# A change to a kernel

A Trainium2 kernel in raw Bass. Each change is traced through the code before it is run; then its result is given, and at the end why.

## The inputs

From the reference program:

~~~python
D_MODEL = 1024
BATCH = 1
SEQ = 1024
DEPTH = 1
HEAD_DIM = 64
SSM_WIDTH = 3 * D_MODEL // 8
FFT_WIDTH = D_MODEL // 4
ATT_WIDTH = D_MODEL - SSM_WIDTH - FFT_WIDTH
SSM_GROUP = 16
SSM_GROUPS = SSM_WIDTH // SSM_GROUP
SSM_STATE = 64
FFT_HEADS = FFT_WIDTH // HEAD_DIM
N_Q_HEADS = ATT_WIDTH // HEAD_DIM
N_KV_HEADS = 2
GQA_GROUP = N_Q_HEADS // N_KV_HEADS
KV_WIDTH = N_KV_HEADS * HEAD_DIM
IN_WIDTH = SSM_WIDTH + FFT_WIDTH + ATT_WIDTH + 2 * KV_WIDTH
WINDOW = 128
BLOCK = 128
KV_SPAN = 3 * BLOCK
D_FF = ((8 * D_MODEL // 3 + 255) // 256) * 256
DT_MIN = 1e-3
DT_MAX = 1e-1
RMS_EPS = 1e-6
NEG_INF = -1e30
PLE_DIM = 256
A_Q_HEADS = 8
A_KV_HEADS = 2
A_GROUP = A_Q_HEADS // A_KV_HEADS
A_WINDOW = 128
B_HEADS = 8
B_PATTERNS = ((128, 1), (512, 4), (2048, 16))
N_HEADS_TOTAL = A_Q_HEADS + B_HEADS
A_Q = A_Q_HEADS * HEAD_DIM
A_KV = A_KV_HEADS * HEAD_DIM
B_W = B_HEADS * HEAD_DIM
D_IN = A_Q + 2 * A_KV + 3 * B_W
D_MIX = A_Q + B_W
D_FF_2 = 2816
NUM_BUCKETS = 32
def setup_inputs(seed=0):
    out = dict(first_inputs(seed))
    for name, value in second_inputs(seed + 1).items():
        if name != "x":
            out[name + "_2"] = value
    return out
def setup_inputs(seed=0):
    import zlib
    import numpy as np
    out = dict(_drawn_inputs(seed))
    spreads = {}
    factors = {'b_ada': 2.981,
     'lam_re': 64.0,
     'log_dt': 24.352,
     'conv_b': 8.0,
     'ffn1_post_g_2': 3.534,
     'sinks_2': 8.0,
     'ffn2_pre_g_2': 3.091,
     'ffn2_post_g_2': 4.49,
     'ple_pre_g_2': 23.616,
     'lam_im': 8.0,
     'b_re': 8.0,
     'b_im': 8.0,
     'c_re': 8.0,
     'c_im': 8.0,
     'ple_post_g_2': 3.883}
    for name, (base, spread) in spreads.items():
        noise = np.random.default_rng([zlib.crc32(name.encode()), seed]).standard_normal(out[name].shape)
        drawn = base * np.exp(spread * noise) if base else spread * noise
        out[name] = __import__('jax').numpy.asarray(drawn.astype(out[name].dtype))
    for name, factor in factors.items():
        out[name] = (out[name] * factor).astype(out[name].dtype)
    return out
~~~

## The kernel

This version passes the check below. Parts that the changes do not touch are left out, as marked.

~~~python
import itertools
from contextlib import ExitStack
import concourse.bass as bass
from concourse import mybir
F32, F32R = mybir.dt.float32, mybir.dt.float32r
ACT, ALU, AX = mybir.ActivationFunctionType, mybir.AluOpType, mybir.AxisListType
P = 128
KB = 1024
SBUF0 = 16512
SEQ, D, HD = 1024, 1024, 64
KT = D // P
TT = SEQ // P
FF = 2816
FT = FF // P
# ... lines 15 to 21 left out
W_B, W_A = 1152, 384
ds = bass.ds
def repeat(e, n, u, body):
    turns = n // u
    if turns > 1:
        with e.Fori(0, turns) as i:
            for j in range(u):
                body(i * u + j, j, i)
    else:
        for j in range(turns * u):
            body(j, j, 0)
    for j in range(turns * u, n):
        body(j, j % u, j // u)
# ... lines 35 to 60 left out
def build(nc, t, out, last=6):
    ctx = ExitStack()
    with ctx:
# ... lines 64 to 66 left out
        def S(name):
            if name not in sems:
                sems[name] = ctx.enter_context(nc.semaphore(name))
            return sems[name]
# ... lines 71 to 103 left out
        aT = at("aT", [P, 2, FT, 512], F32, 0)
# ... lines 105 to 134 left out
        G_UP = [seg("up0", "pair", cols(t["w_up"]), FT)]
        G_DN = [[seg("dn0", "rows", rows(t["w_down"][0]), FT // 2) for _ in range(2)]]
        G_UP += [seg("up1", "pair", cols(t["ffn1_w_gu_2"]), FT)]
        G_DN += [[seg("dn1", "rows", rows(t["ffn1_w_down_2"][0]), FT // 2) for _ in range(2)]]
        G_Z2 = seg("z2", "cols", cols(t["w_in_2"]), 9)
        G_OUT2 = [seg("out2", "rows", rows(t["w_out_2"][0]), 4) for _ in range(2)]
        G_UP += [seg("up2", "pair", cols(t["ffn2_w_gu_2"]), FT)]
        G_DN += [[seg("dn2", "rows", rows(t["ffn2_w_down_2"][0]), FT // 2) for _ in range(2)]]
# ... lines 143 to 169 left out
        def stream_load(e, first, end):
            for _, kind, ap, n, g0 in segs:
                lo, hi = max(first, g0), min(end, g0 + n)
                if lo < hi:
                    repeat(e, hi - lo, NBUF, lambda i, j, turn: load_chunk(
                        e, kind, ap, i + (lo - g0), i + lo, (lo + j) % NBUF))
        def stream_split(e, first, end):
            def body(i, j, turn, g0, n, both=True):
                b = (g0 + j) % NBUF
                if both:
                    wait_alone(e, S(f"w_loaded{b}"), turn * 32 + 32 * ((g0 + j) // NBUF + 1), S("idc"))
# ... lines 181 to 187 left out
            if first <= G_DFT < end:
                stream_split(e, first, G_DFT)
                repeat(e, min(end, G_GLU) - G_DFT, NBUF, lambda i, j, turn: body(i, j, turn, G_DFT, 2048, False))
# ... lines 191 to 195 left out
            if first < end:
                repeat(e, end - first, NBUF, lambda i, j, turn: body(i, j, turn, first, 2048))
# ... lines 198 to 696 left out
        def down_pe(e, p):
            for grp in range(2):
                g0 = NG_G[p][grp]
                s0 = DN_S[p] + grp * 11
                def chunk(g, m, j0, first, end):
                    b = (s0 + j0) % 3
                    e.wait_ge(S("a_split"), s0 + 1 + m)
                    lhs = lambda kk, i: (a_hi[b][:, kk, i * P:(i + 1) * P], a_lo[b][:, kk, i * P:(i + 1) * P])
                    rows_chunk_pe(e, g, (g0 + j0) % NBUF, lhs, ("n_tmp", p * 8) if grp else ("f_out", freed), first, end, p)
                freed = [1 + FT * (F_OF[p] + 1)] * 2 + [2 + FT * (F_OF[p] + 1)] * 2
                chunk(g0, 0, 0, True, False)
                repeat(e, 9, 3, lambda i, j, turn: chunk(i + (g0 + 1), i + 1, 1 + j, False, False))
                chunk(g0 + 10, 10, 10, False, True)
        DN_S = {1: 0, 2: 22, 4: 44}
        def split_a(e, p, grp, m, j0, act):
            s0 = DN_S[p] + grp * 11
            b = (s0 + j0) % 3
            src = aT[:, grp].rearrange("p (m k) n -> p m k n", k=2)[:, ds(m, 1), :, :].rearrange("p o k n -> p (o k) n")
            if act:
                g = NG_G[p][grp] + m
                wait_alone(e, S("w_used"), g - 2, S("idc"))
                e.activation(a_hi[b][:], src, ACT.Copy).then_inc(S("a_hi"), 1)
            else:
                e.wait_ge(S("a_hi"), s0 + 1 + m)
                e.tensor_tensor(a_lo[b][:], src, a_hi[b][:].bitcast(F32), ALU.subtract).then_inc(S("a_split"), 1)
        def down_act(e, p):
            post_load_act(e, p)
            e.wait_ge(S("f_out"), 2 + FT * (F_OF[p] + 1))
            repeat(e, 9, 3, lambda i, j, turn: split_a(e, p, 0, i + 2, 2 + j, True))
            for m in range(2):
                split_a(e, p, 1, m, m, True)
            post_load1_act(e, p)
            for T in range(4):
                post_sq_act(e, p, T)
            split_a(e, p, 1, 2, 2, True)
            for T in range(4):
                post_store_act(e, p, T)
                norm_sq_act(e, p + 1, T)
            split_a(e, p, 1, 3, 3, True)
            split_a(e, p, 1, 4, 4, True)
            for T in (0, 2):
                norm_scale_act(e, p + 1, T)
            repeat(e, 6, 3, lambda i, j, turn: split_a(e, p, 1, i + 5, 5 + j, True))
            e.wait_ge(S("a_split"), DN_S[p] + 22)
            tail_act(e, p)
        def down_dve(e, p):
            repeat(e, 9, 3, lambda i, j, turn: split_a(e, p, 0, i + 2, 2 + j, False))
            for m in range(2):
                split_a(e, p, 1, m, m, False)
            for T in range(4):
                post_dve(e, p, T)
            split_a(e, p, 1, 2, 2, False)
            for T in range(4):
                norm_r_dve(e, p + 1, T)
            split_a(e, p, 1, 3, 3, False)
            split_a(e, p, 1, 4, 4, False)
            e.wait_ge(S("m_r"), (p + 1) * 8 + 4)
            for T in (1, 3):
                norm_scale_dve(e, p + 1, T)
            repeat(e, 6, 3, lambda i, j, turn: split_a(e, p, 1, i + 5, 5 + j, False))
            tail_dve(e, p)
        F_OF = {1: 0, 2: 1, 4: 2}
        P_OF = (1, 2, 4)
        def tail_act(e, p):
            post_sq_act(e, p, 4)
            post_sq_act(e, p, 5)
            norm_out_act(e, p + 1, 0)
            for T in (4, 5):
                post_store_act(e, p, T)
                norm_sq_act(e, p + 1, T)
            post_sq_act(e, p, 6)
            post_sq_act(e, p, 7)
            if p == 4:
                ple_turned_act(e)
            for T in (6, 7):
                post_store_act(e, p, T)
                norm_sq_act(e, p + 1, T)
            for T in (4, 6):
                norm_scale_act(e, p + 1, T)
            norm_out_act(e, p + 1, 1)
        def tail_dve(e, p):
            post_dve(e, p, 4)
            post_dve(e, p, 5)
            norm_out_dve(e, p + 1, 0)
            post_dve(e, p, 6)
            post_dve(e, p, 7)
            if p == 4:
                ple_turned_dve(e)
            for T in range(4, 8):
                norm_r_dve(e, p + 1, T)
            e.wait_ge(S("m_r"), (p + 1) * 8 + TT)
            for T in (5, 7):
                norm_scale_dve(e, p + 1, T)
# ... lines 790 to 797 stand in the diff
            for T in range(4):
                post_store_act(e, p, T)
                norm_sq_act(e, p + 1, T)
            for T in (0, 2):
                norm_scale_act(e, p + 1, T)
            tail_act(e, p)
        def out_dve(e, p):
            for T in range(4):
                post_dve(e, p, T)
            for T in range(4):
                norm_r_dve(e, p + 1, T)
            e.wait_ge(S("m_r"), (p + 1) * 8 + 4)
            for T in (1, 3):
                norm_scale_dve(e, p + 1, T)
            tail_dve(e, p)
        def up_part(e, i, b, o, halves):
            wh, wl = w_view(b, "cols", "hi"), w_view(b, "cols", "lo")
            for m in range(2):
                for k in range(KT):
                    mm = three(e, [PS[:, o + 2 * m + h, :] for h in halves],
                               (wh[:, k, m * P:(m + 1) * P], wl[:, k, m * P:(m + 1) * P]),
                               [pair_of(k, h) for h in halves], k == 0, k == KT - 1)
            return mm
        def up_pe(e, f):
            g0, n = G_UP[f], NORM_OF[f]
            def part(u):
                b, m = (g0 + u // 2) % NBUF, u % 2
                wh, wl = w_view(b, "cols", "hi"), w_view(b, "cols", "lo")
                return lambda k: (wh[:, k, m * P:(m + 1) * P], wl[:, k, m * P:(m + 1) * P])
            first_pe(e, n, [(g0 + u // 2, part(u), "w_used" if u % 2 else None) for u in range(4)])
            def chunk(i, j, turn):
                e.wait_ge(S("w_split"), i + (g0 + 3))
                e.wait_ge(S("f_out"), i + (3 + FT * f))
                up_part(e, i, (g0 + 2 + j) % NBUF, 4 * (j % 2), [0, 1]).then_inc(S("w_used"), 1)
            repeat(e, FT - 2, 6, chunk)
        NORM_OF = [1, 2, 4]
        def up_act(e, f):
            for h in range(2):
                e.wait_ge(S(f"x_st{h}"), 64 * NORM_OF[f])
            def chunk(i, j, turn):
                o = 4 * (j % 2)
                gate, val = PSr[:, o * 512:(o + 2) * 512], PSr[:, (o + 2) * 512:(o + 4) * 512]
                e.wait_ge(S("w_used"), i + (G_UP[f] + 1))
                if isinstance(i, int) and i == FT - 1:
                    for m in range(2):
                        split_a(e, P_OF[f], 0, m, m, True)
                wait_alone(e, S("f_out"), i + (2 + FT * f), S("idc"))
                if f:
                    e.activation(act1[:], gate, ACT.Silu).then_inc(S("f_act"), 1)
                    return
                one = lambda c: vec[:, ds(i + c, 1)]
                e.activation(act1[:], gate, ACT.Identity, scale=one(VC["conv_w"] + 2 * FT), bias=one(VC["conv_b"]))\
                 .then_inc(S("f_act"), 1)
                e.activation(aT[:, :, ds(i, 1), :].rearrange("p h o n -> p h (o n)"), val.rearrange("p (h n) -> p h n", h=2), ACT.Identity,
# ... lines 852 to 858 stand in the diff
                gate, val = PSr[:, o * 512:(o + 2) * 512], PSr[:, (o + 2) * 512:(o + 4) * 512]
                a = aT[:, :, ds(i, 1), :].rearrange("p h o n -> p h (o n)")
                both = lambda v: v.rearrange("p (h n) -> p h n", h=2)
                last_one = isinstance(i, int) and i == FT - 1
                if last_one:
                    split_a(e, P_OF[f], 0, 0, 0, False)
                if f:
                    e.wait_ge(S("f_act"), i + (2 * FT + 1 + FT * (f - 1)))
                    e.tensor_tensor(a, both(act1[:]), both(val), ALU.mult).then_inc(S("f_out"), 1)
                    if last_one:
                        split_a(e, P_OF[f], 0, 1, 1, False)
                    return
                one = lambda tap, c: vec[:, ds(i + (VC["conv_w"] + (2 * tap + c) * FT), 1)]
                tap = lambda dst, src, w: e.scalar_tensor_tensor(dst, src, w, dst, ALU.mult, ALU.add).then_inc(S("f_tap"), 1)
                e.wait_ge(S("f_act"), i * 2 + 1)
                tap(act1[:, 1:], gate[:, 0:SEQ - 1], one(0, 0))
                e.wait_ge(S("f_tap"), i * 6 + 1)
                tap(act1[:, 0:SEQ - 1], gate[:, 1:], one(2, 0))
                e.wait_ge(S("f_act"), i * 2 + 2)
                tap(a[:, 0, 1:], val[:, 0:511], one(0, 1))
                tap(a[:, 1, :], val[:, 511:SEQ - 1], one(0, 1))
                e.wait_ge(S("f_tap"), i * 6 + 4)
                tap(a[:, 0, :], val[:, 1:513], one(2, 1))
                tap(a[:, 1, 0:511], val[:, 513:], one(2, 1))
                if last_one:
                    split_a(e, P_OF[f], 0, 1, 1, False)
                e.wait_ge(S("f_gelu"), i + 1)
                e.wait_ge(S("f_tap"), i * 6 + 6)
                e.tensor_tensor(a, both(act1[:]), a, ALU.mult).then_inc(S("f_out"), 1)
            repeat(e, FT, 6, chunk)
        u_nat = at("u_nat", [P, CH, SSM_W], F32, 32 * KB)
        fT = at("fT", [P, 2, SEQ], F32, 52 * KB)
        zh = [at(f"zh{i}", [P, SEQ], F32R, i * 4 * KB) for i in range(2)]
        zl = [at(f"zl{i}", [P, SEQ], F32R, 8 * KB + i * 4 * KB) for i in range(2)]
        zv = at("zv", [P, SEQ], F32, 16 * KB)
        vbias = at("vbias", [P, 640], F32, 20 * KB)
        Z1 = [(0, "u", 0, P, 0, 0, 0), (0, "u", P, P, 0, 0, 1), (1, "u", 0, P, 0, 0, 2), (1, "f", P, P, 0, 0, 0),
              (2, "f", 0, P, 0, 0, 1), (2, "q", P, P, 0, 0, 0), (3, "q", 0, P, 0, 0, 1), (3, "m", 0, P, 0, 0, 2),
              (3, "q", P, P, 0, 0, 2), (4, "p", 0, P, 0, 0, 0), (4, "k", 0, P, 0, 0, 3), (4, "m", 0, P, 0, 0, 3),
              (4, "p", 0, P, 0, 0, 1), (4, "t", 0, P, 0, 8, 0), (4, "t", 0, P, 0, 8, 1), (4, "v", P, P, 0, 8, 0),
              (4, "t", 0, P, 0, 8, 2), (4, "m", 0, P, 0, 0, 4)]
        u_tr = at("u_tr", [P, 3, SEQ], F32, 16 * KB)
        Z2 = [(0, "q", 0, P, 0, 0, 0), (0, "q", P, P, 0, 0, 1), (1, "q", 0, P, 0, 0, 2), (1, "q", P, P, 0, 0, 3),
              (2, "k", 0, P, 0, 0, 4), (2, "v", P, P, 0, 8, 0)]
        Z2 += [(3 + r // 2, "q" if r < 4 else "k", r % 2 * P, P, 0, 0, 5 + r) for r in range(8)]
        Z2 += [(7 + c, "v", 0, 256, 4 * h, 4, P + 256 * c) for c in range(2) for h in range(2)]
        ZS = [(Z1, G_Z1), (Z2, G_Z2)]
        Z_TO_DRAM = [[w for w, s in enumerate(slots) if s[1] in "qkv"] for slots, _ in ZS]
        def z_slots(z):
            slots, _ = ZS[z]
            own = [[w for w, s in enumerate(slots_) if s[1] not in "mp"] for slots_, _ in ZS]
            last = lambda k, w: max(x for x in own[k] if ZS[k][0][x][0] == ZS[k][0][w][0]) == w
            inner = sum(not last(k, w) for k in range(z) for w in own[k])
            kept = sum(len(Z_TO_DRAM[k]) for k in range(z))
            for w, s in enumerate(slots):
                end = s[1] not in "mp" and last(z, w)
                yield w, s, end, inner, kept
                inner += s[1] not in "mp" and not end
                kept += s[1] in "qkv"
        def z_count(z, w, kinds):
            return sum(1 for k, s in enumerate(ZS[z][0]) if k < w and s[1] in kinds)
        def z_freed(e, z, w):
            kind = ZS[z][0][w][1]
            if kind in "uft":
                e.wait_ge(S("z_uf"), z_count(z, w + 1, "uft"))
            elif kind == "m":
                e.wait_ge(S("mod_v"), 1 + z_count(z, w + 1, "m"))
            elif kind == "p":
                e.wait_ge(S("pw_ev"), z_count(z, w + 1, "p") + 1)
            elif z and kind == "v":
                e.wait_ge(S("z_vs"), z_count(z, w + 1, "v"))
            else:
                e.wait_ge(S("z_lo"), z_count(z, w + 1, "qkv") + (len(Z_TO_DRAM[0]) if z else 0))
        def z_all_freed(e, z):
            for w in range(len(ZS[z][0]) - 4, len(ZS[z][0])):
                z_freed(e, z, w)
        def z_pe(e, z):
            slots, g0 = ZS[z]
            n = 0 if z == 0 else 3
            def part(c, c0, width):
# ... lines 939 to 1158 left out
        def ssm_turns(e, body):
            body(0, 0, 0)
            body(1, 1, 0)
            repeat(e, TURNS - 2, 2, lambda i, j, turn: body(i + 2, j, turn))
        def ssm_act(e):
            e.wait_ge(S("ff_y2"), 4)
            e.dma_start(drow[:], t["d_skip"][0].partition_broadcast(P)).then_inc(S("ss_ld"), 16)
            def turn_(i, j, turn):
# ... lines 1167 to 1210 left out
        def ssm_sp(e):
            def turn_(i, j, turn):
# ... lines 1213 to 1232 left out
        def ssm_pool(e):
# ... lines 1234 to 1245 left out
            def turn_(i, j, turn):
# ... lines 1247 to 1270 left out
        def ssm_pe(e):
            e.wait_ge(S("ff_y2"), 4)
            def turn_(i, j, turn):
# ... lines 1274 to 1333 left out
        def ssm_dve(e):
# ... lines 1335 to 1341 left out
            def turn_(i, j, turn):
# ... lines 1343 to 1382 left out
            for m in range(3):
                e.wait_ge(S("ss_yh"), 2 * m + 2)
                for hf in range(2):
                    e.tensor_tensor(LO(m, hf), yT[:, m, hf * 512:hf * 512 + 512], HI(m, hf).bitcast(F32), ALU.subtract).then_inc(S("ss_yl"), 1)
            e.wait_ge(S("w_used"), G_GLU + 1)
            for m in range(3):
                e.wait_ge(S("gl_s"), m + 1)
                e.tensor_tensor(yT[:, m, :], yT[:, m, :], sig[:, m, :], ALU.mult).then_inc(S("gl_y"), 1)
                e.wait_ge(S("gl_h"), 2 * m + 2)
                for hf in range(2):
                    e.tensor_tensor(LO(m, hf), yT[:, m, hf * 512:hf * 512 + 512], HI(m, hf).bitcast(F32), ALU.subtract).then_inc(S("gl_l"), 1)
        class Head:
            def __init__(self, q_row, k_row, k_ver, v_col, v_ver, row, slot, half, tab, off, width, keys, sink):
                self.q_row, self.k_row, self.k_ver, self.v_col, self.v_ver = q_row, k_row, k_ver, v_col, v_ver
                self.row, self.slot, self.half, self.tab, self.off, self.width = row, slot, half, tab, off, width
                self.keys, self.sink = keys, sink
        class Att:
            def __init__(self, name, z, heads, h0, ch0, width):
                self.name, self.z, self.heads, self.h0, self.ch0 = name, z, heads, h0, ch0
                self.n = len(heads) * TT
                self.qs = 512 if width <= 512 else 1024
                self.units, self.chunks = [], []
                for m in range(self.n):
                    k0, k1 = heads[m // TT].keys(m % TT)
                    q = []
                    for c in range(k0, k1, 4):
                        q.append((len(self.chunks) + len(q), c, min(c + 4, k1)))
                    self.units.append((heads[m // TT], m % TT, k0, k1, q))
                    self.chunks += q
            def unit_end(self, m):
                return self.ch0 + (self.units[m][4][-1][0] + 1 if m >= 0 else 0)
            def group(self, g):
                us = self.units[4 * g:4 * g + 4]
                return us, min(u[2] for u in us), max(u[3] for u in us)
            def last_unit(self, key, ver):
                return max(i for i, h in enumerate(self.heads) if (h.k_ver if key == "k" else h.v_ver) == ver) * TT + TT
        near2 = lambda b: (max(b - 1, 0), min(b + 2, TT))
        near1 = lambda b: (max(b - 1, 0), b + 1)
        causal = lambda b: (0, b + 1)
        att_bi = Att("bi", 0, [Head(h * HD, 384 + h // 3 * HD, h // 3, 0, 0, h // 3 * HD, 5 + h // 2, h % 2, h, P, 3 * P, near2, h)
                               for h in range(6)], 0, 0, 384)
        att_ab = Att("ab", 1, [Head(h * HD, 512 + h // 4 * HD, h // 4, 0, 0, h // 4 * HD, h // 2, h % 2, h, P, 2 * P, near1, 6 + h)
                               for h in range(8)] +
                     [Head(640 + h * HD, 1152 + h * HD, 2 + h, P + h // 2 * P, 1 + h // 2, h % 2 * HD, 4 + h // 2, h % 2, 8 + h,
                           896, SEQ, causal, None) for h in range(8)], 6, len(att_bi.chunks), 1024)
        SCR = R2 + (G_OUT1[0] + 2) % NBUF * 16 * KB
        assert (G_OUT2[0] + 2) % NBUF == (G_OUT1[0] + 2) % NBUF
        class AttMem:
            def __init__(self, s, ph, pl, kbs, q2, kh, kl, tab, v, pr):
                w = 1024 if s.qs == 1024 else 384
                self.ph = at(f"ph_{s.name}", [P, kbs, 512], F32R, ph)
                self.pl = at(f"pl_{s.name}", [P, kbs, 512], F32R, pl)
                self.q2 = [at(f"q2_{s.name}{i}", [P, SEQ], F32R, o) for i, o in enumerate(q2)]
                self.kk = [[at(f"{n}_{s.name}{i}", [P, SEQ], F32R, o) for n, o in (("k2h", kh[i]), ("k2l", kl[i]))] for i in range(2)]
                self.tab = [at(f"tab_{s.name}{i}", [P, w], F32, o) for i, o in enumerate(tab)]
                self.v = [[at(f"{n}_{s.name}{i}", [P, TT, P], F32R, o + k * 4 * KB) for k, n in enumerate(("vvh", "vvl"))]
                          for i, o in enumerate(v)]
                self.pr = [at(f"pr_{s.name}{i}", [P, w], F32, o) for i, o in enumerate((*pr, SCR))]
                self.rr = [at(f"rr_{s.name}{i}", [P, 512], F32, SCR + 4 * KB + i * 2 * KB) for i in range(2)]
                self.t = [at(f"t_{s.name}{i}", [P, 2, 512], F32, SCR + 8 * KB + i * 4 * KB) for i in range(2)]
        k_ = lambda *v: [int(x * KB) for x in v]
        mem_bi = AttMem(att_bi, 44 * KB, 0, 5, k_(24, 28), k_(32, 18), k_(36, 40), k_(57, 58.5), k_(10), k_(54, 55.5))
        mem_ab = AttMem(att_ab, 0, 16 * KB, 8, k_(32, 36), k_(40, 44), k_(48, 52), k_(56, 60), k_(64, 72), k_(80, 84))
        sk = at("sk", [P, 14], F32, R3 + 7328)
        ast = at("ast", [P, 4, 8], F32, R3 + 7392)
        NM, DEN, ES, RD = range(4)
        oh_b = at("oh_b", [BUCKETS + 1, W_B], F32, 60 * KB)
        oh_a = at("oh_a", [BUCKETS + 1, W_A], F32, 60 * KB + 4608)
        relb = at("relb", [BUCKETS, 16], F32, 66 * KB)
        relb1 = at("relb1", [BUCKETS + 1, 16], F32, 66 * KB + 512)
        tst = [at("tst_a", [16, W_A], F32, 74 * KB + 512), at("tst_b", [16, W_B], F32, 76 * KB)]
        PIECES = [(0, 0, W_A)] + [(1, c, min(c + 512, W_B)) for c in range(0, W_B, 512)]
        def tab_pe(e, q):
            k, c, c1 = PIECES[q]
            if q == 0:
                e.wait_ge(S("rb"), 2)
            wait(e, S("tb_ev"), q - 1)
            e.matmul(PS[0:16, 2 + q % 2, 0:c1 - c], relb1[:], (oh_b if k else oh_a)[:, c:c1], start=True, stop=True)\
             .then_inc(S("tb_mm"), 1)
        def tab_act(e, q):
# ... lines 1463 to 1470 stand in the diff
                e.dma_start(tabd[r, :, 0:w], tst[k][r, :].unsqueeze(1).to_broadcast([8, P, w])).then_inc(S("tb_st"), 16)
        def tab_dve(e):
            e.wait_ge(S("oh_ld"), 48)
            e.memset(relb1[BUCKETS:BUCKETS + 1, :], 1.0).then_inc(S("rb"), 1)
            e.tensor_copy(relb1[0:BUCKETS, :], relb[:]).then_inc(S("rb"), 1)
        def att_load_q(e, s, a, h):
            d = s.heads[h]
            sem = S(f"at_q_{s.name}{h % 2}")
            if h >= 2:
                e.wait_ge(S("at_s"), s.h0 * TT + (h - 1) * TT)
            for i in range(2):
                e.dma_start(a.q2[h % 2][i * HD:(i + 1) * HD, :].bitcast(F32), qkd[i][d.q_row:d.q_row + HD, :]).then_inc(sem, 16)
            if s is att_bi:
                tab = t["bias1"][d.tab]
            else:
                tab = bass.AP(tensor=tabd.tensor, offset=127 + d.tab * P * W_B, ap=[[W_B - 1, P], [1, d.width]])
            e.dma_start(a.tab[h % 2][:, 0:d.width], tab).then_inc(sem, 16)
        def att_load_k(e, s, a, h):
            d = s.heads[h]
            if h and s.heads[h - 1].k_ver == d.k_ver:
                return
            if d.k_ver >= 2:
                e.wait_ge(S("at_s"), s.h0 * TT + s.last_unit("k", d.k_ver - 2))
            for i in range(2):
                for r in range(2):
                    e.dma_start(a.kk[d.k_ver % 2][i][r * HD:(r + 1) * HD, :].bitcast(F32), qkd[i][d.k_row:d.k_row + HD, :])\
                     .then_inc(S(f"at_k_{s.name}{d.k_ver % 2}"), 16)
        def att_load_v(e, s, a, h):
            d = s.heads[h]
            if h and s.heads[h - 1].v_ver == d.v_ver:
                return
            if d.v_ver >= 2:
                e.wait_ge(S("at_pv"), s.h0 * 2 + s.last_unit("v", d.v_ver - 2) // 4)
            for i in range(2):
                e.dma_start(a.v[d.v_ver % 2][i][:].bitcast(F32), vd[i][:, :, d.v_col:d.v_col + P]).then_inc(S(f"at_v_{s.name}{d.v_ver % 2}"), 16)
        def att_sp(e, s, a):
            for par in range(2):
                e.wait_ge(S(f"z_st{par}"), z_stores(s.z, par))
            if s.z == 0:
                e.wait_ge(S("ss_yt"), 6)
                for h in range(2):
                    att_load_k(e, s, a, 0) if h == 0 else None
                    att_load_q(e, s, a, h)
                e.dma_start(oh_b[:], t["oh_b"]).then_inc(S("oh_ld"), 16)
                e.dma_start(oh_a[:], t["oh_a"]).then_inc(S("oh_ld"), 16)
                e.dma_start(relb[:], t["rel_bias_2"]).then_inc(S("oh_ld"), 16)
                e.wait_ge(S("gl_l"), 6)
                e.wait_ge(S("gl_h"), 6)
                att_load_v(e, s, a, 0)
                for h in range(2, len(s.heads)):
                    att_load_k(e, s, a, h)
                    att_load_q(e, s, a, h)
                return
            for h in range(2, len(s.heads)):
                att_load_k(e, s, a, h)
                att_load_q(e, s, a, h)
                att_load_v(e, s, a, h)
        def att_first_sp(e, s, a):
            e.wait_ge(S("tb_st"), 32)
            e.wait_ge(S("x_st1"), 64 * 3)
            q0 = len(Z_TO_DRAM[0])
            for q in (q0, q0 + 4):
                e.wait_ge(S(f"z_st{q % 2}"), 32 * (q // 2 + 1))
            att_load_k(e, s, a, 0)
            att_load_q(e, s, a, 0)
            att_load_q(e, s, a, 1)
            e.wait_ge(S(f"z_st{(q0 + 5) % 2}"), 32 * ((q0 + 5) // 2 + 1))
            att_load_v(e, s, a, 0)
        def att_pe(e, s, a):
            if s.z == 0:
                e.wait_ge(S("ss_ye"), 6)
            else:
                z_all_freed(e, 1)
            n, g_ = s.h0 * TT, s.h0 * 2
            def scores(m):
                d, b, k0, k1, _ = s.units[m]
                h = m // TT
                if b == 0:
                    e.wait_ge(S(f"at_q_{s.name}{h % 2}"), 48 * (h // 2 + 1))
                    e.wait_ge(S(f"at_k_{s.name}{d.k_ver % 2}"), 64 * (d.k_ver // 2 + 1))
# ... lines 1551 to 1592 left out
            for m in range(s.n):
# ... lines 1594 to 1601 left out
                if s is att_bi and 4 <= m < 4 + len(PIECES):
                    tab_pe(e, m - 4)
        def att_act(e, s, a):
# ... lines 1605 to 1638 left out
            for m in range(s.n):
# ... lines 1640 to 1649 left out
                if s is att_bi and 4 <= m < 4 + len(PIECES):
# ... lines 1651 to 1751 left out
                    if k < 3:
                        e.wait_ge(S("gate_rdy"), grp * 3 + k + 1)
                    else:
                        e.wait_ge(S("w_used"), G_PLE[grp] + 4)
                    if grp:
                        e.wait_ge(S("n_y"), 8 + k + 1)
                    e.activation(gs[:, k, :], ys(k), ACT.Sigmoid).then_inc(S("gs"), 1)
                for k in range(4):
                    post_sq_act(e, 5, grp * 4 + k)
                    post_store_act(e, 5, grp * 4 + k)
        def ple_dve(e):
            for T in range(TT):
                post_dve(e, 5, T)
        with nc.Block() as block:
            @block.sync
            def _(e):
                prep_sp(e)
                late_sp(e, 0, 2)
                stream_load(e, NBUF, G_DFT)
                late_sp(e, 2, 10)
                stream_load(e, G_DFT, G_DFT + 1)
                late_sp(e, 10, 18)
                stream_load(e, G_DFT + 1, G_DFT + 2)
                late_sp(e, 18, 26)
                stream_load(e, G_DFT + 2, G_DFT + 4)
                late_sp(e, 26, 32)
                stream_load(e, G_DFT + 4, G_OUT1[0] + 2)
                ssm_sp(e)
                att_sp(e, att_bi, mem_bi)
                e.wait_ge(S("at_yl"), 6)
                stream_load(e, G_OUT1[0] + 2, G_Z2 + 9)
                att_first_sp(e, att_ab, mem_ab)
                stream_load(e, G_Z2 + 9, G_OUT2[0] + 2)
                att_sp(e, att_ab, mem_ab)
                e.wait_ge(S("at_yl"), 22)
                stream_load(e, G_OUT2[0] + 2, G_DN[2][1] + NBUF)
                ple_sp(e)
                stream_load(e, G_DN[2][1] + NBUF, g_end)
                for h in range(2):
                    e.wait_ge(S(f"x_st{h}"), 64 * last)
            @block.gpsimd
            def _(e):
                prep_pool(e)
                stream_split(e, 0, G_GLU)
                ssm_pool(e)
                stream_split(e, G_GLU, G_OUT1[0] + 2)
                att_pool(e, att_bi, mem_bi)
                stream_split(e, G_OUT1[0] + 2, G_OUT2[0] + 2)
                att_pool(e, att_ab, mem_ab)
                stream_split(e, G_OUT2[0] + 2, g_end)
            @block.tensor
            def _(e):
                prep_pe(e)
                z_pe(e, 0)
                fft_pe(e)
                ssm_pe(e)
                att_pe(e, att_bi, mem_bi)
                out_pe(e, 0)
                for f, p in ((0, 1), (1, 2)):
                    up_pe(e, f)
                    down_pe(e, p)
                z_pe(e, 1)
                att_pe(e, att_ab, mem_ab)
                out_pe(e, 3)
                up_pe(e, 2)
                down_pe(e, 4)
                ple_pe(e)
            @block.scalar
            def _(e):
                prep_act(e)
                prep_exp_act(e)
                norm_out_act(e, 0, 0)
                norm_out_act(e, 0, 1)
                fft_loads(e)
                z_act(e, 0)
                fft_act(e)
                prep_act_end(e)
                ssm_act(e)
                e.wait_ge(S("sk_ld"), 32)
                att_act(e, att_bi, mem_bi)
# ... lines 1832 to 1837 stand in the diff
                    z_act(e, 1)
                    att_act(e, att_ab, mem_ab)
                    out_act(e, 3)
                if last > 4:
                    up_act(e, 2)
                    down_act(e, 4)
                if last > 5:
                    ple_act(e)
            @block.vector
            def _(e):
                prep_dve(e)
                norm_out_dve(e, 0, 0)
                norm_out_dve(e, 0, 1)
                chain_dve(e)
                late_dve(e, 2)
                z_dve(e, 0)
                fft_dve(e)
                ssm_dve(e)
                att_dve(e, att_bi, mem_bi)
                out_dve(e, 0)
                for f, p in ((0, 1), (1, 2)):
                    if last > p:
                        up_dve(e, f)
                        down_dve(e, p)
                if last > 3:
                    z_dve(e, 1)
                    att_dve(e, att_ab, mem_ab)
                    out_dve(e, 3)
                if last > 4:
                    up_dve(e, 2)
                    down_dve(e, 4)
                if last > 5:
                    ple_dve(e)
def constants():
    import math
    import numpy as np
    f = np.float32
    n = np.arange(SEQ)
    ang = 2 * np.pi * (np.outer(n, n) % SEQ) / SEQ
    dft = np.stack([np.cos(ang).reshape(TT, P, SEQ), -np.sin(ang).reshape(TT, P, SEQ)], 1).reshape(2 * SEQ, SEQ)
    h = np.arange(HD)
    angh = 2 * np.pi * (np.outer(h, h) % HD) / HD
    head = np.zeros((P, 2, P))
    for a in range(2):
        s = slice(a * HD, (a + 1) * HD)
        head[s, 0, s], head[s, 1, s] = np.cos(angh), np.sin(angh)
    dist = np.abs(np.arange(P)[:, None] + P - np.arange(3 * P)[None, :])
    slopes = np.exp2(f(-8.0) * np.arange(1, 7, dtype=f) / f(6))
    bias1 = f(8) * np.where(dist <= P, -slopes[:, None, None] * dist.astype(f), f(NEG))
    def one_hot(first, width, count):
        d = first - np.arange(width)
        nf = np.maximum(d, 1).astype(f)
        large = 16 + (np.log(nf / f(16)) / f(math.log(2048 / 16)) * f(16)).astype(np.int32)
        bucket = np.where(d < 16, np.maximum(d, 0), np.minimum(large, BUCKETS - 1))
        oh = np.zeros((BUCKETS + 1, width), f)
        oh[bucket, np.arange(width)] = 1
        c = count(d) * (d >= 0)
        oh[BUCKETS] = np.where(c > 0, np.log(np.maximum(c, 1)), NEG)
        return oh
    oh_a = one_hot(255, W_A, lambda d: d <= 127)
    oh_b = one_hot(1023, W_B, lambda d: (d <= 128) * 1 + (d % 4 == 0) * (d <= 512) + (d % 16 == 0) * (d <= 2048))
    return {"dft": dft.astype(f), "dft_head": head.astype(f), "bias1": bias1.astype(f), "oh_a": oh_a, "oh_b": oh_b}
def kernel(**inputs):
    import numpy as np
    import concourse.bacc as _bacc
    from concourse.bass_utils import run_bass_kernel_spmd
    arrays = {k: np.ascontiguousarray(v) for k, v in inputs.items()}
    arrays.update(constants())
    nc = _bacc.Bacc("TRN2", target_bir_lowering=False, num_devices=1)
    t = {k: nc.dram_tensor(k, v.shape, F32, kind="ExternalInput").ap() for k, v in arrays.items()}
    out = nc.dram_tensor("out", (1, SEQ, D), F32, kind="ExternalOutput").ap()
    build(nc, t, out)
    nc.compile()
    r = run_bass_kernel_spmd(nc, [arrays], core_ids=[0])
    return r.results[0]["out"]
~~~

## The check

Each version is built for the chip and then run in the instruction-level simulator with its race detector on. The run must end, and the outputs must be finite and agree with the reference within bounds. A version can fail by a data race, a semaphore race, a deadlock, NaN or inf, wrong values, a read of memory that it has not written, or a refusal by the build. The simulator fills memory that was never written with NaN and refuses most reads of bytes that still belong to an earlier tile.

## Change 1, to the kernel above

~~~diff
--- before.py
+++ after.py
@@ -790,8 +790,6 @@
             norm_out_dve(e, p + 1, 1)
         def out_act(e, p):
             e.wait_ge(S("at_yl"), 6 if p == 0 else 22)
-            if p == 0:
-                e.wait_ge(S("tb_st"), 32)
             post_load_act(e, p)
             for T in range(4):
                 post_sq_act(e, p, T)
@@ -852,7 +850,12 @@
                              scale=one(VC["conv_w"] + 3 * FT), bias=one(VC["conv_b"] + FT)).then_inc(S("f_act"), 1)
                 e.wait_ge(S("f_tap"), i * 6 + 2)
                 e.activation(act1[:], act1[:], ACT.Gelu_apprx_tanh).then_inc(S("f_gelu"), 1)
-            repeat(e, FT, 6, chunk)
+            if f:
+                repeat(e, FT, 6, chunk)
+                return
+            repeat(e, 12, 6, chunk)
+            e.wait_ge(S("tb_st"), 32)
+            repeat(e, FT - 12, 6, lambda i, j, turn: chunk(i + 12, j, turn))
         def up_dve(e, f):
             def chunk(i, j, turn):
                 o = 4 * (j % 2)
@@ -1463,8 +1466,7 @@
             k, c, c1 = PIECES[q]
             e.wait_ge(S("tb_mm"), q + 1)
             e.activation(tst[k][:, c:c1], PS[0:16, 2 + q % 2, 0:c1 - c], ACT.Copy, scale=8.0).then_inc(S("tb_ev"), 1)
-            if q + 1 < len(PIECES):
-                return
+        def tab_store_act(e):
             e.wait_ge(S("tb_ev"), len(PIECES))
             for k, w in enumerate((W_A, W_B)):
                 r = slice(8 * k, 8 * k + 8)
@@ -1832,6 +1834,8 @@
                 out_act(e, 0)
                 for f, p in ((0, 1), (1, 2)):
                     if last > p:
+                        if f == 0:
+                            tab_store_act(e)
                         up_act(e, f)
                         down_act(e, p)
                 if last > 3:
~~~

### Trace

1. Hunks, in order:
   - `out_act` loses `wait_ge(S("tb_st"), 32)` for p == 0, ahead of `post_load_act`.
   - `up_act` with f == 0 splits 22 chunks into 12 and 10, with the `tb_st` wait between. It touches `aT`, `act1`, PSUM banks 0-7, `f_act`, `f_gelu`.
   - `tab_act` keeps only the evacuation into `tst`; the wait on `tb_ev` and two DMAs `tst` -> `tabd` move into `tab_store_act`.
   - The scalar block calls `tab_store_act(e)` after `out_act(e, 0)`, before `up_act(e, 0)`.

2. Is `tb_ev` still met? PIECES is (0,0,384) plus c = 0, 512, 1024 for 1152 columns: 4 pieces. `att_act` calls `tab_act` for m = 4..7, giving `tb_ev` 4. `tab_store_act` waits for 4 on the same engine afterwards, and runs once (`f == 0`, last = 6). The loop issues two DMAs, each `.then_inc(S("tb_st"), 16)`: total 32, needed by both waiters. All contributions are required, so no partial count is mistaken for completion.

3. Can the later issue deadlock? The SP waits for `tb_st` 32 in `att_first_sp`, after `stream_load(e, G_OUT1[0] + 2, G_Z2 + 9)`. Weight chunks for out1, up0, down0, up1 and down1 precede that wait in SP order. ACT issues the stores before chunk 0 of up0, needing only `out_act(0)` to end, which depends on nothing behind the SP's wait. `tab_pe` waits on `tb_ev`, not `tb_st`. The cycle does not exist.

4. Bytes. `aT` is [P, 2, 22, 512] fp32 at 0: half h, tile i starts at 44h + 2i KB, ending at 88 KB. `tst_a` is 384*4 = 1536 B at 74.5 KB, ending at 76 KB; `tst_b` is 4608 B at 76 KB, ending at 80.5 KB. In half 1, `tst_a` lies in tile 15 (74-76), `tst_b` in tiles 16, 17, 18 (76-82). Half 0 ends at 44 KB and never touches them.

5. Does any `aT` write come before the wait? Chunks 0..11 write half 1 up to 68 KB: 6.5 KB below `tst_a`. The wait for 32 follows, then chunk 12 writes 68-70, and chunk 15 is the first overlap. DVE also writes `aT`: its `tap(a[:, 1, :], ...)` waits for `f_act` at i*2 + 2, which for i = 15 is 32. That is reached only after ACT's value activation for chunk 15, itself behind `tb_st`. The final multiply is behind `f_gelu`. Every writer is ordered after the DMA reads.

6. Does the split preserve indices? `repeat(e, 12, 6)` gives a Fori of 2 turns, i = 0..11. `repeat(e, 10, 6)` has turns = 1, so plain Python: j = 0..5 gives i = 12..17, then local 6..9 with j = 0..3 gives i = 18..21. Bank offset `4 * (j % 2)`: i = 12 -> 0, 17 -> 4, 18 -> 0, 21 -> 4, the parity PE and DVE use. Waits at i = 12 are `w_used` G_UP + 13, `f_out` 14, `f_tap` 74, all linear in i. The last i is int 21, so both `split_a` calls still occur. `vec[:, ds(i + c, 1)]` takes an int as the former static tail did. f = 1, 2 return on the old loop.

7. Does something overwrite `tst` between its evacuation and the delayed reads? During the rest of attention, the former DMA reads had no `tb_st` wait until `out_act`, and printed `mem_bi` tiles end at 60 KB or sit at SCR in R2. SP weight loads for out1 and up0 likewise had no `tb_st` wait of their own before, and such buffers are live beside `aT`.

8. The remaining window is `out_act(0)` with its DVE partner: post, norm and `norm_out`. Their addresses are left out. The same helpers serve down phases: `post_sq_act`, `post_store_act`, `norm_sq_act` for T 0..3 run before `split_a(..., 1, i + 5, ...)` reads half 1 tiles 10..21, covering 68-88 KB. The buffers that the down phases use for those T therefore sit off tiles 15-18. The normalised pair from `norm_out` is read by `up_pe` while `aT` is filled, so it is off `aT` too. Tail work for T 4..7 follows the wait for `a_split` 22, so that argument is weaker for any buffer special to the tail; the deciding lines are left out. Nothing printed places one at 74.5-80.5 KB.

9. Is `tabd` finished before use? `att_first_sp` keeps `wait_ge(S("tb_st"), 32)` before `att_load_q` reads it. The Trainium skill's DMA page says the data has landed only at the full increment; 32 is the full count of both DMAs.

10. No fault was found. The riskiest access is the delayed DMA read of `tst` against `aT` tiles 15-18, closed by `e.wait_ge(S("tb_st"), 32)` before chunk 12. Residual doubt is a hidden buffer of the out phase over `tst`. The forecast is a pass.

Verdict before the run: it passes the check (chance of passing: 82 in 100).

### Result

The version passed the check. It also gave the right result on a Trainium2 chip.

## Why change 1 passed

A near version failed with a data race:

~~~text
RaceCondition: Single-core race (core 0)
WRITE(aT_73) without proper synchronization with prior op READ(tst_a_233) that updates tb_st to 16, but this WRITE only waited on tb_st >= 0. The prior op is SDMA packets on HWDGE queue of Activation (qActDynamicHW) engines 0,1,2,3,4,5,6,7 (#48 on engine 0).
Prior Instruction I-15381 : ACT DMACopy wait:S[tb_ev]>=4 out=[dt.float32@tabd_set:[[1152, 1024], [1, 1], [1, 384]]] in=[dt.float32@tst_a_233_set:[[384, 8], [0, 128], [1, 384]]] queue=qActDynamicHW mode=Copy oob_is_err=True cce_op=AluOpType.bypass single_packet=False ant_dge_precooked=False  update:S[tb_st]+=16
[cut]
~~~

From that version to this one:

~~~diff
--- before.py
+++ after.py
@@ -851,5 +851,10 @@
                 e.wait_ge(S("f_tap"), i * 6 + 2)
                 e.activation(act1[:], act1[:], ACT.Gelu_apprx_tanh).then_inc(S("f_gelu"), 1)
-            repeat(e, FT, 6, chunk)
+            if f:
+                repeat(e, FT, 6, chunk)
+                return
+            repeat(e, 12, 6, chunk)
+            e.wait_ge(S("tb_st"), 32)
+            repeat(e, FT - 12, 6, lambda i, j, turn: chunk(i + 12, j, turn))
         def up_dve(e, f):
             def chunk(i, j, turn):
~~~

The stores of the bias table now issue after `out_act(e, 0)`, just before `up_act(e, 0)`, and they read `tst`, which shares bytes with `aT`. `tst_a` occupies 74.5 to 76 KB and `tst_b` 76 to 80.5 KB. Tile i of half 1 of `aT` starts at 44 + 2i KB, so chunks 15 to 18 overwrite them.

`repeat(e, 12, 6, chunk)` reaches only 68 KB, and `e.wait_ge(S("tb_st"), 32)` stands before chunk 12. The two DMAs add 16 each, so 32 needs both complete. DVE writes to `aT` follow through `f_act` (32 for chunk 15), which ACT raises only after its wait.

The near version has the single `repeat(e, FT, 6, chunk)` and no `tb_st` wait there. Its message names exactly this pair: `WRITE(aT_73)` against `READ(tst_a_233)`, the DMA of I-15381, with the write having "only waited on tb_st >= 0". The cut message does not say which engine or chunk wrote; likely chunk 15. The deciding rule comes from the message and from the DMA skill page: of a DMA's own semaphore count only the full one shows that its reads are finished, and issuing it earlier on the same engine is not enough for a compute write behind it. The order of stores and writes comes from the code.

The trace in hindsight. The forecast was right, and steps 4 and 5 decided it with the overlap and the wait ahead of chunk 12.

Step 8 is false in "reads half 1 tiles 10..21, covering 68-88 KB": tile 10 starts at 44 + 20 = 64 KB, so the range is 64-88 KB. It still covers tiles 15 to 18, so the argument keeps its force for the buffers of the down phases.

Steps 7 and 8 rested partly on left-out lines: the place of the weight buffers and of the buffers used in `out_act`. The simulator pass settles, for this build, the doubt about a hidden buffer over `tst`; the chip run gave the right result, which does not by itself prove the order there.

To carry over. When DMA stores are moved later than before, compute which bytes of their source the next phase reuses, and check that the first overlapping write on every writing engine is ordered behind the stores that read those bytes, as here by a wait for the full count of both stores, either its own wait or, as for DVE here through `f_act`, another engine's.
